# A change to a kernel

A Trainium2 kernel in Tile. Each change is traced through the code before it is run; then its result is given, and at the end why.

## The inputs

From the reference program:

~~~python
D_MODEL = 1024
BATCH = 1
SEQ = 512
DEPTH = 1
HEAD_DIM_A = 64
WIDTH_A = D_MODEL // 2
N_HEADS_A = WIDTH_A // HEAD_DIM_A
HEAD_DIM_B = 64
WIDTH_B = D_MODEL // 2
N_HEADS_B = WIDTH_B // HEAD_DIM_B
CONV_K = 5
CHUNK = 64
N_DIR = 2
N_GROUPS = 4
EXPERTS_PER_GROUP = 8
N_EXPERTS = N_GROUPS * EXPERTS_PER_GROUP
TOP_K = 2
D_EXPERT = D_MODEL // 4
N_MOD = 6
EPS = 1e-6
NEG_INF = -1e30
SPLIT_WIDTHS = (3 * WIDTH_A, WIDTH_A, 2 * N_DIR * N_HEADS_A,
                2 * WIDTH_B, WIDTH_B, WIDTH_B, 2 * N_DIR * N_HEADS_B, 2 * D_MODEL)
D_IN = sum(SPLIT_WIDTHS)
SPLIT_POINTS = tuple(sum(SPLIT_WIDTHS[: i + 1]) for i in range(len(SPLIT_WIDTHS) - 1))
DEPTH_2 = 2
MLA_HEADS = 4
QK_NOPE_DIM = 128
QK_ROPE_DIM = 64
QK_HEAD_DIM = QK_NOPE_DIM + QK_ROPE_DIM
V_HEAD_DIM = 128
Q_LORA_RANK = 256
KV_LORA_RANK = 128
ROPE_THETA = 10000.0
SB_HEADS = 4
SB_HEAD_DIM = 128
D_FF = 2816
CONV_WIDTH = 3
BLOCK_Q = 128
SUB = 16
N_SUB = BLOCK_Q // SUB
MLA_WIDTH = MLA_HEADS * V_HEAD_DIM
def setup_inputs(seed=0):
    out = dict(first_inputs(seed))
    for name, value in second_inputs(seed + 1).items():
        if name != "x":
            out[name + "_2"] = value
    return out
def setup_inputs(seed=0):
    import zlib
    import numpy as np
    out = dict(_drawn_inputs(seed))
    spreads = {}
    factors = {'ada_b': 5.421,
     'norm_mix_g': 8.0,
     'norm_ffn_g': 5.012,
     'gdn_norm_g': 8.0,
     'mlstm_i_bias': 31.403,
     'mlstm_f_bias': 2.734,
     'mlstm_norm_g': 8.0,
     'final_norm_g': 2.78,
     'g_norm1_2': 8.0,
     'b_in_2': 7.641,
     'g_q_lat_2': 8.0,
     'g_kv_lat_2': 8.0,
     'g_q_head_2': 8.0,
     'g_k_head_2': 8.0,
     'g_norm2_2': 6.512,
     'b_conv_2': 7.055}
    for name, (base, spread) in spreads.items():
        noise = np.random.default_rng([zlib.crc32(name.encode()), seed]).standard_normal(out[name].shape)
        drawn = base * np.exp(spread * noise) if base else spread * noise
        out[name] = __import__('jax').numpy.asarray(drawn.astype(out[name].dtype))
    for name, factor in factors.items():
        out[name] = (out[name] * factor).astype(out[name].dtype)
    return out
~~~

## The kernel

This version passes the check below. Parts that the changes do not touch are left out, as marked.

~~~python
import contextlib
import numpy as np
import concourse.bacc as bacc
import concourse.bass as bass
import concourse.tile as tile
from concourse import mybir
from concourse.bass_utils import run_bass_kernel_spmd
F32 = mybir.dt.float32
F32R = mybir.dt.float32r
BF16 = mybir.dt.bfloat16
I32 = mybir.dt.int32
U32 = mybir.dt.uint32
# ... lines 13 to 17 left out
P = 128
T = 512
D = 1024
KD = 8
EPS = 1e-6
NEG = -1.0e30
NMAIN, NEXT = 16, 16
NSLOT = NMAIN + NEXT
# ... lines 26 to 31 left out
def _consts():
    p = np.arange(P)
    same = (p[:, None] // 64) == (p[None, :] // 64)
    parts = [("ident", np.eye(P))]
    parts.append(("nrev", np.where(p[:, None] > p[None, :], -1.0, 0.0)))
# ... lines 37 to 41 left out
    parts.append(("rot", rot))
# ... lines 43 to 45 left out
    parts.append(("sel", sel.reshape(P, 64)))
    parts.append(("row32", np.broadcast_to((p % 32 == 0)[:, None], (P, P))))
    parts.append(("latn", np.where(p < 32, 1 / 256, 1 / 128)[:, None]))
    parts.append(("causal", np.where(p[None, :] <= p[:, None], 0.0, NEG)))
    inv = 1.0 / (np.float32(10000.0) ** (np.arange(32, dtype=np.float32) * np.float32(2.0 / 64)))
    parts.append(("freq", inv.astype(np.float32)[p % 32][:, None]))
# ... lines 52 to 56 left out
    parts += [
# ... lines 58 to 67 left out
    parts += [
# ... lines 69 to 76 left out
    for name, a in parts:
# ... lines 78 to 145 left out
class Build:
    def __init__(self, tc, I, O, order=None):
        self.tc, self.nc, self.I, self.O = tc, tc.nc, I, O
# ... lines 149 to 163 left out
    def mm(self, out, lhsT, rhs, start=True, stop=True):
        return self.nc.tensor.matmul(out, lhsT, rhs, start=start, stop=stop)
# ... lines 166 to 176 left out
    def dma(self, q, out, in_):
        return getattr(self.nc, q).dma_start(out, in_)
# ... lines 179 to 200 left out
    def setup(self, ctx):
        tc, nc = self.tc, self.nc
        self.gp = ctx.enter_context(tc.tile_pool(name="gp", bufs=1))
        self.ps = ctx.enter_context(tc.tile_pool(name="ps", bufs=1, space=PSUM))
        self.dp = ctx.enter_context(tc.tile_pool(name="dp", bufs=1, space=DRAM))
# ... lines 206 to 226 left out
    def pd(self, name="pd"):
        return self.ps.tile([P, T], F32, tag="d", bufs=self.ps_d, name=name)
    def pc(self, name="pc"):
        return self.ps.tile([P, T], F32, tag="c", bufs=self.ps_c, name=name)
# ... lines 231 to 270 left out
    def unit(self, key, sel):
# ... lines 272 to 281 left out
        return (i,) + self.ready.pop(i)
# ... lines 283 to 296 left out
    def _ahead(self, i):
        self._loads()
        while self.nsplit < len(self.order_in) and sum(s[0] != "raw" for _, s in self.order_in[i + 1:self.nsplit + 1]) <= self.w_ahead:
# ... lines 300 to 308 left out
            elif self.last[k] == j:
# ... lines 310 to 337 left out
    def fmu(self, key, sel, act, bank=None):
        ps = self.lead_ps.pop((key, sel), None)
        if ps is None:
            u = self.unit(key, sel)
            ps = (bank or self.pd)()
# ... lines 343 to 355 left out
    def lead_g(self, units, act, last=0):
        us = [self.unit(*u) for u in units]
        yield
        ps = [self.pd() for _ in us]
        nk = us[0][1].shape[1]
        def mm(i, k):
            self.mm3(ps[i], us[i][1][:, k, :], us[i][2][:, k, :], act[0][:, k, :], act[1][:, k, :], k == 0, k == nk - 1)
# ... lines 363 to 377 left out
    def ada(self, w, c, bias, out, groups, eng=None):
        for g in groups:
            ps = self.ps.tile([P, T], F32, tag="a", bufs=self.ps_a, name="pa")
            pend = None
            for j in range(9):
                if j < 8:
# ... lines 384 to 392 left out
                    else:
                        h = KD // 2
                        for k in range(h, KD):
                            self.act(t[:, k, :], t[:, k, :], AF.Copy, scale=c[:, k:k + 1])
# ... lines 397 to 411 left out
    def ada_first(self, w, c, bias, out, pool):
        r = pool.tile([P, KD, 32], F32, name="crep")
        self.nc.vector.tensor_copy(r, c.unsqueeze(2).to_broadcast([P, KD, 32]))
        pcol = self.ps.tile([P, T], F32, tag="a", bufs=self.ps_a, name="pa")
# ... lines 416 to 432 left out
    def rsqrt(self, v):
# ... lines 434 to 436 left out
        self.act(y, t, AF.Exp, scale=-0.5)
# ... lines 438 to 450 left out
    def stats_mm(self, ps, k, sq, w=None, n=KD - 1):
# ... lines 452 to 469 left out
        ps = self.pc("pn")
# ... lines 471 to 486 left out
        ps = self.pc(name)
# ... lines 488 to 490 left out
    def modulate(self, xs, rb, A, B, hi, lo, pool):
        nc = self.nc
        pend = None
        for k in range(KD + 1):
            if k < KD:
                t = pool.tile([P, T], F32, tag="md", bufs=4, name="md")
                self.tt(t, xs[k], rb, OP.mult)
                self.act(hi[:, k, :], t, AF.Identity, scale=A[:, k:k + 1], bias=B[:, k:k + 1])
# ... lines 499 to 502 left out
    def proj_norm(self, *args):
        with self.tc.tile_pool(name="pn", bufs=1, reuse_waits="tile") as pool:
            yield from self.proj_norm_in(pool, *args)
    def proj_norm_in(self, pool, units, act, x, gt, A, B, nxt):
# ... lines 507 to 511 left out
        st, pend = self.pc("pst"), None
# ... lines 513 to 519 left out
        pd = [self.pd() for _ in us]
        def mm(ps, u, a, c, ks):
            for k in ks:
                self.mm3(ps[:, c], u[1][:, k, :], u[2][:, k, :], a[0][:, k, c], a[1][:, k, c], k == 0, k == nk - 1)
        def resid(i, c):
            m = m0 + i
            self.stt(x[:, m, c], pd[i][:, c], gt[:, m:m + 1], x[:, m, c], OP.mult, OP.add)
# ... lines 527 to 552 left out
        def subs(n):
            while len(wait) > n:
                k, c, t = wait.pop(0)
                self.stt(lo[:, k, c], t, B[:, k:k + 1], hi[:, k, c].bitcast(F32), OP.add, OP.subtract)
        c, d = C
        for i in range(NL):
            mm(pd[i], us[i], act, c, range(nk))
# ... lines 560 to 567 left out
        for i in range(NL):
            mm(pd[i], us[i], act, d, range(nk))
# ... lines 570 to 574 left out
            elif i == 1:
# ... lines 576 to 583 left out
        pv = [self.pd() for _ in vs]
# ... lines 585 to 643 left out
    def tok_major(self, w, n0, evac, dim=KD):
# ... lines 645 to 647 left out
        for t in range(4):
            if t % 2 == 0:
                ps = self.pd(self.nm("tm"))
# ... lines 651 to 666 left out
    def conv5(self, ps, wname, nt, j, out):
        self.act(out, ps, AF.Copy, scale=self.vc(wname, 2 * nt + j))
# ... lines 669 to 672 left out
    def softplus(self, x, out, mx, tag):
# ... lines 674 to 677 left out
        self.act(e, c, AF.Exp, scale=-1.0)
# ... lines 679 to 692 left out
        ps = self.fm(*self.gate_unit, self.h)
# ... lines 694 to 780 left out
    def gdn_pre(self, qk, v, decay=None):
# ... lines 782 to 790 left out
        for j in range(4):
# ... lines 792 to 795 left out
            self.act(r, r, AF.Exp, scale=-0.5)
# ... lines 797 to 820 left out
    def gdn(self, g, mx, qk, v, Y, Tm, z_d, o_d, side=None, decay=None):
# ... lines 822 to 934 left out
        py = self.pc("pY")
# ... lines 936 to 941 left out
        for d in range(2):
            for par in range(2):
# ... lines 944 to 946 left out
                if par:
                    self.act(dst, src, AF.Copy, scale=-1.0)
# ... lines 949 to 1073 left out
        of = o.rearrange("p n h e -> p (n h) e")
        self.act(sq, of, AF.Square, scale=0.125)
# ... lines 1076 to 1090 left out
    def spill_fm(self, w, n0, nm, dram, conv=None, bias=None):
        for m in range(nm):
# ... lines 1093 to 1096 left out
            elif bias is not None:
                self.ts(st, ps, bias[:, m:m + 1], None, OP.add)
            elif m % 2:
# ... lines 1100 to 1114 left out
    def mlstm_gates(self, gp, mp):
# ... lines 1116 to 1169 left out
        for d in range(2):
            self.act(self.em[:, d], pev[:, d, :, 8 * d:8 * d + 8], AF.Exp, scale=-1.0)
# ... lines 1172 to 1184 left out
    def mlstm(self, mp, qk, v_d, o_d, oh, ol):
# ... lines 1186 to 1214 left out
        for i in range(len(steps) + 1):
# ... lines 1216 to 1229 left out
            if i > 0:
                f, a = steps[i - 1]
                r = rowt.pop(i - 1)
                if a == 0:
                    po = [[self.pc("pm") if hh == 0 else self.pd("pm") for _ in range(2)] for hh in range(2)]
# ... lines 1235 to 1240 left out
                if a == 3:
# ... lines 1242 to 1258 left out
                    out = self.mlstm_out(mp, f, hs, o_d, oh, ol)
# ... lines 1260 to 1267 left out
    def mlstm_out(self, mp, f, hs, o_d, oh, ol):
# ... lines 1269 to 1279 left out
        self.act(e, e, AF.Exp, scale=-1.0)
# ... lines 1281 to 1283 left out
        self.act(sq, hs, AF.Square, scale=0.125)
# ... lines 1285 to 1296 left out
        ps = self.pc("pht")
        for n in range(4):
            self.tr(ps[:, n * P:(n + 1) * P], hv[:, n], self.ident)
        self.act(oh[:, f, :], ps, AF.Copy)
        self.tt(ol[:, f, :], ps, oh[:, f, :].bitcast(F32), OP.subtract)
        yield 0.5
    def gate_loads(self, gate_d, c, pool, ahead=3):
        gt = {}
        def get(m):
# ... lines 1306 to 1309 left out
            self.act(gt[m], gt[m], AF.Tanh, scale=0.5)
# ... lines 1311 to 1319 left out
    def branch_a(self, w, act, ya, gate_d, pool, ahead=3):
        get = self.gate_loads(gate_d, 0, pool, ahead)
        for m in range(KD):
# ... lines 1323 to 1325 left out
            ps = self.pd()
# ... lines 1327 to 1330 left out
    def merge(self, w, act, ya, gate_d, dst, pool):
        get = self.gate_loads(gate_d, 1, pool)
        pend = None
        for m in range(KD):
# ... lines 1335 to 1337 left out
            ps = self.pd()
# ... lines 1339 to 1347 left out
    def merge_split(self, y, yh, yl):
        self.act(yh, y, AF.Copy, scale=0.5)
# ... lines 1350 to 1352 left out
        st, pend = self.pc("pst"), None
# ... lines 1354 to 1363 left out
    def route_start(self, xp, pool, xT, sh, sc, wrt):
# ... lines 1365 to 1381 left out
        self.plt = self.ps.tile([P, T], F32, tag="a", bufs=self.ps_a, name="plt")
# ... lines 1383 to 1388 left out
        def ready(k):
# ... lines 1390 to 1392 left out
            self.act(xa, xT[:, k, :], AF.Copy, scale=A[:, k:k + 1])
# ... lines 1394 to 1402 left out
            else:
                lt = pool.tile([36, T], F32, tag="xa", bufs=2, name="lt")
                self.act(lt, self.plt[0:36, :], AF.Copy)
                pl = self.pl = self.pd("plog")
# ... lines 1407 to 1412 left out
    def route(self, rp):
# ... lines 1414 to 1446 left out
        oh = t("oh", 2, 4, 32)
        for c, q in ((0, q1), (1, q2)):
            tt(oh[:, c].rearrange("p n (g e) -> p n g e", g=4), q.unsqueeze(2).to_broadcast([P, 4, 4, 8]), gb, OP.mult)
        tt(os[:, 0:4], oh[:, 0], oh[:, 1], OP.add)
        of = os.rearrange("p n e -> p (n e)")
# ... lines 1452 to 1480 left out
        tt(dots[0], oh, rk.unsqueeze(1).to_broadcast([P, 2, 4, 32]), OP.mult)
# ... lines 1482 to 1488 left out
        tt(dots[1], oh, row(L), OP.mult)
# ... lines 1490 to 1507 left out
        self.tab = self.mg.tile([P, 4, NSLOT], F32, name="tab")
# ... lines 1509 to 1513 left out
        ov, nx, st = t("ov", 32), self.mg.tile([P, 32], F32, name="nx"), self.mg.tile([P, 32], F32, name="nst")
# ... lines 1515 to 1526 left out
        tt(dots[0], oh, row(st), OP.mult)
        ts(fl, fl, 999.0, None, OP.add)
        red(cx, dots[0], axis=AX.X, op=OP.add)
        tt(cx, cx, fl, OP.add)
        self.ext_in = st, nx, cx, px
        nf = t("nf", NMAIN)
        ts(nf, cnt[:, 0:NMAIN], 64.0, None, OP.is_gt)
        self.stt(nf, cnt[:, NMAIN:2 * NMAIN], 64.0, nf, OP.is_gt, OP.max)
        self.need = self.mg.tile([P, NMAIN], I32, name="need")
        nc.vector.tensor_copy(self.need, nf)
    def table_rows(self, hc, hv):
        for c, eng in ((0, None), (1, self.nc.gpsimd)):
            s = slice(4 * c, 4 * c + 4)
            sh = [P, 4, 4, hc.shape[2]]
            self.tt(hv[:, s], hc[:, s].unsqueeze(2).to_broadcast(sh), self.vals[:, s].unsqueeze(3).to_broadcast(sh), OP.mult, eng=eng)
    def table(self, hp, hv, cols):
        pt = self.pc("ptab")
        n = 4 * hv.shape[3]
        for i in range(8):
            self.mm(pt[:, 0:n], hp[i // 4][:, i % 4], hv[:, i].rearrange("p a x -> p (a x)"), i == 0, i == 7)
        pv = pt[:, 0:n].rearrange("p (a x) -> p a x", a=4)
        self.ts(self.ids[:, cols], pv[:, 0, :], OOB, None, OP.add)
        self.nc.vector.tensor_copy(self.tab[:, :, cols], pv)
    def route_extra(self, scratch):
        nc = self.nc
        st, nx, cx, px = self.ext_in
        i128 = self.cc("iota128")
        hp = [a.rearrange("p (n x) -> p n x", n=4) for a in scratch[0:2]]
        for c in range(2):
            self.tt(hp[c], i128.unsqueeze(1).to_broadcast([P, 4, P]), px[:, c].unsqueeze(2).to_broadcast([P, 4, P]), OP.is_equal)
        hc = scratch[2][:, 0:8 * NEXT].rearrange("p (i x) -> p i x", i=8)
        hv = scratch[3][:, 0:32 * NEXT].rearrange("p (i a x) -> p i a x", i=8, a=4)
        self.tt(hc, i128[:, 0:NEXT].unsqueeze(1).to_broadcast([P, 8, NEXT]),
                cx.rearrange("p c n -> p (c n)").unsqueeze(2).to_broadcast([P, 8, NEXT]), OP.is_equal)
        self.table_rows(hc, hv)
        self.ext_in = st, nx, hp, hv, scratch
    def route_extra2(self):
        nc = self.nc
        st, nx, hp, hv, scratch = self.ext_in
        i128 = self.cc("iota128")
        self.table(hp, hv, slice(NMAIN, NSLOT))
        st, nx = [v[0:1, :].unsqueeze(1).to_broadcast([1, NEXT, 32]) for v in (st, nx)]
        col = i128[0:1, 0:NEXT].unsqueeze(2).to_broadcast([1, NEXT, 32])
        a, b = [v[0:1, 0:NEXT * 32].rearrange("p (x e) -> p x e", e=32) for v in scratch[0:2]]
        self.tt(a, st, col, OP.is_le)
        self.tt(b, st, nx, OP.add)
        self.tt(b, b, col, OP.is_gt)
        self.tt(a, a, b, OP.mult)
        self.tt(a, a, i128[0:1, 0:32].unsqueeze(1).to_broadcast([1, NEXT, 32]), OP.mult)
        ef = self.mg.tile([1, NEXT + 1], F32, name="xe")
        nc.vector.tensor_reduce(ef[:, 0:NEXT], a, axis=AX.X, op=OP.add)
        nc.vector.tensor_reduce(ef[:, NEXT:], self.ext_in[1][0:1, :], axis=AX.X, op=OP.add)
        self.ext = self.mg.tile([1, NEXT + 1], I32, name="moe_ext")
        nc.vector.tensor_copy(self.ext, ef)
    def gather(self, idx, i):
        x = self.xg[i % len(self.xg)]
        self.nc.gpsimd.indirect_dma_start(out=x, out_offset=None, in_=self.xa_d, in_offset=bass.IndirectOffsetOnAxis(ap=idx, axis=0),
                                          bounds_check=T - 1, oob_is_err=False)
        return x
    def moe_xt(self, mp, x):
        xt = mp.tile([P, KD, P], F32, tag="xt", bufs=2, name="xt")
        xv = x.rearrange("p (q k) -> p k q", k=KD)
        for b in range(2):
            ps = self.pc("pxt")
            for k in range(4):
                self.tr(ps[:, k * P:(k + 1) * P], xv[:, 4 * b + k, :], self.ident)
            self.tt(xt[:, 4 * b:4 * b + 4, :], ps.rearrange("p (k t) -> p k t", k=4),
                    self.b8[:, 4 * b:4 * b + 4].unsqueeze(2).to_broadcast([P, 4, P]), OP.add)
        return xt
    def moe_up(self, ps, xt, gu, k, parts):
        for i, r, n in parts:
            self.mm(ps[i][r:r + n, :], xt[:, k, r:r + n], gu[i][:, :, k, :], k == 0, k == KD - 1)
    def moe_act(self, s, ps, w, rows):
        self.act(s[rows], ps[rows, 0:256], AF.Silu)
        self.stt(s[rows], s[rows], w[rows], ps[rows, 256:512], OP.mult, OP.mult)
    def moe_st(self, mp, ss):
        n = len(ss)
        pt = self.pc("pst")
        for i, s in enumerate(ss):
            sv = s.rearrange("p (q k) -> p k q", k=2)
            for k in range(2):
                self.tr(pt[:, (2 * i + k) * P:(2 * i + k + 1) * P], sv[:, k, :], self.ident)
# ... lines 1609 to 1621 stand in the diff
                    part(k, narrow, False, False)
        part(1, wide, False, True)
        ys = []
        for py in pys:
            yh, yl = [mp.tile([P, T], F32R, tag="y", bufs=4, name=n) for n in ("yh", "yl")]
            self.act(yh, py, AF.Copy)
            self.tt(yl, py, yh.bitcast(F32), OP.subtract)
            ys.append((yh, yl))
        return ys
    def moe_hot(self, tok):
        oh = self.gp.tile([P, T], F32R, tag="sq", bufs=2, name="toh")
        self.ts(oh, self.tokens, tok, None, OP.is_equal)
        return oh
    def moe_back(self, y, oh, h, ks):
        for j in ks:
            k, s = 4 * h + j, slice(j * P, (j + 1) * P)
            ps = self.pc("pb")
            self.mm(ps, y[0][:, s], oh, True, False)
            self.mm(ps, y[1][:, s], oh, False, True)
            x = self.mx[:, k, :]
            self.stt(x, ps, self.mgt[:, k:k + 1], x, OP.mult, OP.add)
    def moe_ring(self, mw, wg, wu, wd, gu_bufs, dn_bufs):
        self.gus, self.dns = {}, {}
        def gu(e, _, eng):
            t = mw.tile([P, 2, KD, 256], F32, tag="gu", bufs=gu_bufs, name="gu")
            self.dma(eng, t[:, 0], wg[e].rearrange("(p k) f -> p k f", k=KD))
            self.dma(eng, t[:, 1], wu[e].rearrange("(p k) f -> p k f", k=KD))
            self.gus[e] = t
        def dn(e, h, eng):
            t = mw.tile([P, 2, T], F32, tag="dn", bufs=dn_bufs, name="dn")
            self.dma(eng, t, wd[e].rearrange("(p k) d -> p k d", k=2)[:, :, h * T:(h + 1) * T])
            self.dns[e, h] = t
        queue, n = [], [0, 0]
        for c in range(NMAIN + 1):
            for f, c_, h in ((gu, c, 0), (dn, c - 1, 0), (dn, c - 1, 1)):
                if 0 <= c_ < NMAIN:
                    for i in range(2):
                        queue.append((f, n[f is dn], c_ + 16 * i, h))
                        n[f is dn] += 1
        def pump(nu, nd, top=99, eng="sync"):
            while queue and top and queue[0][1] < (nd + dn_bufs if queue[0][0] is dn else nu + gu_bufs):
                f, _, e, h = queue.pop(0)
                f(e, h, eng)
                top -= 1
        return pump
    def moe_rows(self, mp):
        nc = self.nc
        self.xg = [mp.tile([P, D], F32, name=f"xg{i}") for i in range(3)]
        for x in self.xg:
            nc.gpsimd.memset(x, 0.0)
        self.sA = [self.gp.tile([P, 256], F32, tag="adacc", bufs=2, name=f"sa{i}") for i in range(2)]
        self.sB = [mp.tile([P, 256], F32, name=f"sb{i}") for i in range(2)]
        for i in range(2):
            nc.gpsimd.memset(self.sA[i][96:128] if i == 0 else self.sA[i][32:64], 0.0)
            nc.gpsimd.memset(self.sB[i][0:32] if i == 0 else self.sB[i][64:96], 0.0)
        self.zero = mp.tile([P, T], BF16, name="zero")
        nc.gpsimd.memset(self.zero, 0.0)
        self.tokens = mp.tile([P, T], F32, name="tokens")
        for i in range(4):
            self.ts(self.tokens[:, i * P:(i + 1) * P], self.cc("iota128"), i * P - OOB, None, OP.add, eng=nc.gpsimd)
    def moe(self, mp, pump, tab_d):
        tab, ids = self.tab, self.ids
        n = NMAIN
        rows = ((slice(0, 64), slice(64, 96)), (slice(32, 64), slice(64, 128))), ((slice(0, 32), slice(64, 128)), (slice(0, 64), slice(96, 128)))
        parts = ((((0, 0, 64), (1, 64, 64)), ((0, 64, 32), (1, 32, 32))), (((1, 0, 64), (0, 64, 64)), ((0, 0, 32), (1, 96, 32))))
        g, xt, ps, s, st, y, oh, need = {}, {}, {}, {}, {}, {}, {}, {}
# ... lines 1688 to 1744 stand in the diff
        ext = self.ext
        n = nc.values_load(ext[0:1, NEXT:NEXT + 1], min_val=0, max_val=NEXT)
        with tc.For_i(0, n, 1) as i:
            e = nc.sync.value_load(ext[0:1, bass.ds(i, 1)], min_val=0, max_val=31)
            gu = mw.tile([P, 2, KD, 256], F32, tag="gu", bufs=gu_bufs, name="gux")
            self.dma("sync", gu[:, 0], wg[bass.ds(e, 1)].rearrange("o (p k) f -> p (o k) f", k=KD))
            self.dma("sync", gu[:, 1], wu[bass.ds(e, 1)].rearrange("o (p k) f -> p (o k) f", k=KD))
            dn = [mw.tile([P, 2, T], F32, tag="dn", bufs=dn_bufs, name="dnx") for _ in range(2)]
            for h in range(2):
                self.dma("sync", dn[h], wd[bass.ds(e, 1)].rearrange("o (p k) d -> p (o k) d", k=2)[:, :, h * T:(h + 1) * T])
            tab = mp.tile([P, 4], F32, tag="tabx", bufs=1, name="tabx")
            self.dma("sync", tab, tab_d[:, :, bass.ds(i + NMAIN, 1)].rearrange("p c o -> p (c o)"))
            ids = mp.tile([P, 1], U32, tag="idsx", bufs=1, name="idsx")
            self.ts(ids, tab[:, 0:1], OOB, None, OP.add)
            w = mp.tile([P, 1], F32, tag="wx", bufs=1, name="wx")
            self.tt(w, tab[:, 1:2], tab[:, 2:3], OP.add)
            x = self.gather(ids, 0)
            self.act(x, x, AF.Copy, scale=tab[:, 3:4])
            xt = self.moe_xt(mp, x)
            ps = self.pd("pgx")
            for k in range(KD):
                self.moe_up([ps], xt, [gu], k, [(0, 0, P)])
            s = self.sA[0]
            self.moe_act(s, ps, w, slice(0, P))
            st = self.moe_st(mp, [s])
            ys = self.moe_down(mp, st, [[d] for d in dn], [(0, 0, P)])
            oh = self.moe_hot(tab[:, 0:1])
            for h in range(2):
                self.moe_back(ys[h], oh, h, range(4))
    def moe_block(self, xT, gt, wg, wu, wd, gu_bufs=6, dn_bufs=8):
        tc = self.tc
        self.mx, self.mgt = xT, gt
        tab_d = self.dp.tile([P, 4, NSLOT], F32, name="tab_d")
        with tc.tile_pool(name="mw", bufs=1, reuse_waits="tile") as mw, tc.tile_pool(name="mg", bufs=1, reuse_waits="tile") as mg:
            pump = self.moe_ring(mw, wg, wu, wd, gu_bufs, dn_bufs)
            pump(0, 0, 7)
            self.mg = mg
            self.moe_rows(mg)
            with tc.tile_pool(name="rp", bufs=1, reuse_waits="tile") as rp:
                self.route(rp)
            with tc.tile_pool(name="mp", bufs=1, reuse_waits="tile") as mp:
                self.moe(mp, pump, tab_d)
                self.moe_extra(mp, mw, wg, wu, wd, tab_d, gu_bufs, dn_bufs)
    def moe_end(self, xT, g, sc, sh):
        tc, nc = self.tc, self.nc
        gf = self.vc("g_fin")
        xs = [xT[:, k, :] for k in range(KD)]
        A = self.gain(g, sc)
        Ag = self.gp.tile([P, KD], F32, name="Ag")
        self.tt(Ag, A, gf, OP.mult)
        g2 = self.gp.tile([P, KD], F32, name="gfin2")
        self.tt(g2, gf, gf, OP.mult)
        w2 = self.gp.tile([P, 1], F32, name="gfin2d")
        self.ts(w2, g2[:, KD - 1:KD], 1.0 / D, None, OP.mult)
        with tc.tile_pool(name="md", bufs=1, reuse_waits="tile") as mc:
            s1, s2 = self.pc("pn"), self.pc("pn")
            sq = []
            for k in range(KD):
                q = mc.tile([P, T], F32, name=f"sqg{k}")
                if k % 2:
                    self.act(q, xs[k], AF.Square)
                else:
                    self.tt(q, xs[k], xs[k], OP.mult)
                sq.append(q)
            self.prime()
            for a, z in ((0, 4), (4, KD - 1)):
                for k in range(a, z):
                    self.stats_mm(s1, k, sq[k])
                for k in range(a, z):
                    self.stats_mm(s2, k, sq[k], g2[:, k:k + 1])
            p2 = self.pc("pn2")
            parts = [self.gp.tile([P, T], F32, tag="sq", bufs=2, name="part") for _ in range(2)]
            nc.vector.tensor_copy(parts[0], s1)
            self.act(parts[1], s2, AF.Copy)
            for i in range(2):
                self.stats_cols(p2, 8 * i, parts[i], sq[KD - 1], w2 if i else None)
            m = self.gp.tile([P, 2, 4], F32, name="m2")
            pv = p2[:, 0:16].rearrange("p (a i n) -> p i a n", a=2, i=2)
            nc.vector.tensor_copy(m, pv[:, 0])
            self.tt(m, m, pv[:, 1], OP.add)
# ... lines 1825 to 1871 left out
    def rms4(self, groups, scale):
        A = self.al
        n = 32 * len(groups)
        ps = self.pc("prr")
# ... lines 1876 to 1880 left out
        self.ts(v, ps[0:n], scale, EPS, OP.mult, OP.add)
        self.act(t, v, AF.Ln)
        self.act(y, t, AF.Exp, scale=-0.5)
# ... lines 1884 to 1891 left out
        ps = self.pc("pr4")
# ... lines 1893 to 1917 left out
    def mla(self, l, o):
# ... lines 1919 to 1924 left out
        with self.tc.tile_pool(name="al", bufs=1, reuse_waits="tile") as self.al:
            yield from self.mla_qkv(l, qn, qr, kn, kp, v)
        with self.tc.tile_pool(name="ae", bufs=1, reuse_waits="tile") as self.al:
# ... lines 1928 to 2018 left out
    def mla_attend(self, qn, qr, kn, kp, v, o):
# ... lines 2020 to 2022 left out
        for h in range(5):
            pp = []
            for n in range(4):
# ... lines 2026 to 2041 left out
                if pend is not None:
                    hp, es = pend
                    if n == 0:
                        po = self.pd("po")
# ... lines 2046 to 2062 left out
        ps = self.pc("prot")
# ... lines 2064 to 2068 left out
    def stick(self, q, k, v, o):
        nc, A = self.nc, self.ap
        pend = None
        for h in range(5):
            zs, ls = [], []
            acc = None
            if h < 4:
                for n in (3, 2, 1, 0):
# ... lines 2077 to 2082 left out
                    self.act(e[:, c:], e[:, c:], AF.Exp, scale=-1.0)
# ... lines 2084 to 2107 left out
            if pend is not None:
                hp, az = pend
                po = self.pd("pso")
# ... lines 2111 to 2116 left out
    def ffn(self, l, xT, gt, yh, yl, pool):
# ... lines 2118 to 2128 left out
        def half(i, which, between):
            j = i + NF * which
            ps = self.fm(*self.half_of(wu, 2816 * which, i), self.h)
            between()
            t = pool.tile([P, T], F32, tag="cv", bufs=4, name="cv")
            self.act(t, ps, AF.Identity, scale=self.vc(wc, 88 + j), bias=self.vc(bc, j))
# ... lines 2135 to 2163 left out
    def attention(self, l, fill_extra=None):
# ... lines 2165 to 2167 left out
        with tc.tile_pool(name="ap", bufs=1, reuse_waits="tile") as ap:
# ... lines 2169 to 2175 left out
            with tc.tile_pool(name="am", bufs=1, reuse_waits="tile") as am:
                self.ap = am
                fill = self.drive(self.mla(l, om), fill)
            with tc.tile_pool(name="as", bufs=1, reuse_waits="tile") as am:
# ... lines 2180 to 2187 left out
    def merged(self, l, gate_d, yh, yl, gt, xd, xT, A, B):
        tc, nc = self.tc, self.nc
        hi, lo = self.h
        with tc.tile_pool(name="my", bufs=1, reuse_waits="tile") as my:
# ... lines 2192 to 2218 left out
    def mixer(self, mod0, mod1, px):
        tc, nc, I, gp, dp = self.tc, self.nc, self.I, self.gp, self.dp
# ... lines 2221 to 2223 left out
        with tc.tile_pool(name="x0", bufs=1, reuse_waits="tile") as x0:
# ... lines 2225 to 2268 left out
        with tc.tile_pool(name="mb", bufs=1, reuse_waits="tile") as mb:
            with tc.tile_pool(name="ms", bufs=1, reuse_waits="tile") as ms:
# ... lines 2271 to 2274 left out
                with tc.tile_pool(name="mq", bufs=1, reuse_waits="tile") as mq:
# ... lines 2276 to 2281 left out
                with tc.tile_pool(name="mx", bufs=1, reuse_waits="tile") as mx:
# ... lines 2283 to 2303 left out
            oh, ol = [ph.enter_context(tc.tile_pool(name=n, bufs=1, side="right", reuse_waits="tile")).tile([P, 4, T], F32R, name=n)
# ... lines 2305 to 2309 left out
            with tc.tile_pool(name="mp", bufs=1, reuse_waits="tile") as mp:
                fill = self.chain(fill, self.branch_in(oa_d, hi, lo), place(), self.branch_a("wa", (hi[:, 0:4], lo[:, 0:4]), ya, mg_d, mp, 2))
                fill = self.drive(self.mlstm(mp, qk, v_d, o_d, oh, ol), fill)
                self.drain(fill)
        with tc.tile_pool(name="mr", bufs=1, reuse_waits="tile") as mr:
            with ph:
# ... lines 2316 to 2321 left out
                self.drain(self.merge("wb", (oh, ol), ya, mg_d, dst, mr))
# ... lines 2323 to 2331 left out
    def run(self, ctx):
        tc, nc, I, O = self.tc, self.nc, self.I, self.O
# ... lines 2334 to 2356 left out
        for l in range(2):
            mod = mods[1 + l]
            gate_d = self.attention(l, self.ada("ada1", c2, self.vc("ada_b1"), mods[1], (1, 2), self.nc.gpsimd) if l == 0 else None)
            with tc.tile_pool(name="yp", bufs=1, reuse_waits="tile") as yp:
                yh, yl = [yp.tile([P, KD, T], F32R, name=n) for n in ("fyh", "fyl")]
                with tc.tile_pool(name="xq", bufs=1, reuse_waits="tile") as xq:
# ... lines 2363 to 2372 left out
def _build(tc, I, O, order):
    with contextlib.ExitStack() as ctx:
        b = Build(tc, I, O, order)
        b.ps_d, b.ps_c, b.ps_a = 3, 4, 1
# ... lines 2377 to 2402 left out
    I = {k: nc.dram_tensor("in_" + k, v.shape, mybir.dt.from_np(v.dtype), kind="ExternalInput").ap() for k, v in arrays.items()}
# ... lines 2404 to 2408 left out
    nc, I, O = _dram(arrays)
# ... lines 2410 to 2415 left out
    nc, I, O = _dram(arrays)
# ... lines 2417 to 2420 left out
~~~

## The check

Each version is built for the chip and then run in the instruction-level simulator with its race detector on. The run must end, and the outputs must be finite and agree with the reference within bounds. A version can fail by a data race, a semaphore race, a deadlock, NaN or inf, wrong values, a read of memory that it has not written, or a refusal by the build. The simulator fills memory that was never written with NaN and refuses most reads of bytes that still belong to an earlier tile. Tile gives a tile its slot at its first write; tiles of one tag take their slots in the order in which the code first writes them, while other ready work may be reordered; a deadlock over slots is found when the kernel is built.

## Change 1, to the kernel above

~~~diff
--- before.py
+++ after.py
@@ -1609,13 +1609,15 @@
         st = self.gp.tile([P, T], F32, tag="mt", bufs=2, name="st").rearrange("p (k t) -> p k t", t=P)
         self.nc.vector.tensor_copy(st[:, 0:2 * n], pt[:, 0:2 * n * P].rearrange("p (k t) -> p k t", t=P))
         return st
-    def moe_down(self, mp, st, dn, wide, narrow=(), need=None):
+    def moe_down(self, mp, st, dn, wide, narrow=(), need=None, between=None):
         pys = [self.pc("py") for _ in dn]
         def part(k, parts, start, stop):
             for py, d in zip(pys, dn):
                 for i, r, n in parts:
                     self.mm(py[r:r + n], st[:, 2 * i + k, r:r + n], d[i][:, k, :], start, stop)
         part(0, wide, True, False)
+        if between is not None:
+            between()
         if narrow:
             with self.tc.If(need > 0):
                 for k in range(2):
@@ -1688,57 +1690,59 @@
         def scale(x):
             if x < n:
                 self.act(g[x], g[x], AF.Copy, scale=tab[:, 3, x:x + 1])
-        def start(x):
-            if x == 0:
-                scale(x)
+        def rows_of(x):
             xt[x] = self.moe_xt(mp, g.pop(x))
             if x + 3 < n:
                 g[x + 3] = self.gather(ids[:, x + 3:x + 4], x + 3)
             need[x] = self.nc.tensor.value_load(self.need[0:1, x:x + 1])
+        def banks(x):
             ps[x] = [self.pd("pgA"), self.pd("pgB") if x % 2 == 0 else self.ps.tile([P, T], F32, tag="a", bufs=self.ps_a, name="pgB")]
+            if x < 2:
+                for i, r, m in parts[x][1]:
+                    self.mm(ps[x][i][r:r + m, :], self.zero[:, 0:m], self.zero)
         def narrow(x):
-            with self.tc.If(need[x] > 0) as c:
+            with self.tc.If(need[x] > 0):
                 for k in range(KD):
                     self.moe_up(ps[x], xt[x], gus, k, parts[x % 2][1])
-            with c.Else():
-                for i, r, m in parts[x % 2][1]:
-                    self.mm(ps[x][i][r:r + m, :], self.zero[:, 0:m], self.zero)
         for x in range(3):
             g[x] = self.gather(ids[:, x:x + 1], x)
         pump(0, 0, eng="gpsimd")
-        start(0)
+        scale(0)
+        rows_of(0)
         scale(1)
         for x in range(n + 2):
             gus = [self.gus[x + 16 * i] for i in range(2)] if x < n else None
+            if x < n:
+                banks(x)
             for k in range(KD):
                 if x < n:
                     self.moe_up(ps[x], xt[x], gus, k, parts[x % 2][0])
                 if k == 1 and 0 < x <= n:
                     st[x - 1] = self.moe_st(mp, s.pop(x - 1))
-                for j in ((), range(k - 1, k), range(6, KD))[min(k, 1) + k // 7] if x > 1 else ():
-                    self.moe_back(y[x - 2][j // 4], oh[x - 2], j // 4, (j % 4,))
+                if k == 4 and x + 1 < n:
+                    rows_of(x + 1)
+                    scale(x + 2)
+                if k in (1, 4) and x > 1:
+                    self.moe_back(y[x - 2][k // 4], oh[x - 2], k // 4, range(4))
+            if 0 < x <= n:
+                c = x - 1
+                y[c] = self.moe_down(mp, st.pop(c), [[self.dns[c + 16 * e, h] for e in range(2)] for h in range(2)],
+                                     *parts[c % 2], need[c], (lambda: narrow(x)) if x < n else None)
+                oh[c] = self.moe_hot(tab[:, 0, c:c + 1])
+            elif x == 0:
+                narrow(0)
             if x < n:
-                narrow(x)
                 i = x % 2
                 s[x] = self.sA[i], self.sB[i]
                 for e in range(2):
                     for r in rows[i][e]:
                         self.moe_act(s[x][e], ps[x][e], tab[:, 1 + e, x:x + 1], r)
                 del ps[x], xt[x]
-            if x + 1 < n:
-                start(x + 1)
-            if x + 2 < n:
-                scale(x + 2)
             if x == 0:
                 self.route_extra([mp.tile([P, T], F32, tag="y", bufs=4, name="xs") for _ in range(4)])
             if x == 1:
                 self.route_extra2()
                 self.dma("scalar", tab_d, tab)
-            if 0 < x <= n:
-                c = x - 1
-                y[c] = self.moe_down(mp, st.pop(c), [[self.dns[c + 16 * e, h] for e in range(2)] for h in range(2)],
-                                     *parts[c % 2], need[c])
-                oh[c] = self.moe_hot(tab[:, 0, c:c + 1])
             pump(2 * (x + 1), 4 * x)
     def moe_extra(self, mp, mw, wg, wu, wd, tab_d, gu_bufs, dn_bufs):
         nc, tc = self.nc, self.tc
~~~

### Trace

1. The diff, in order.
   - `moe_down` gains `between`, called after `part(0, wide, True, False)`. It touches the two `py` banks (tag "c") and whatever the callback touches.
   - `start` is split into `rows_of` (tags "xt" and "c", `g`, `need`) and `banks` (tags "d" and "a").
   - The zero matmuls move from `c.Else()` in `narrow` to `banks`, under `if x < 2`.
   - `rows_of(x + 1)` and `scale(x + 2)` move to `k == 4`. `moe_back` runs at k = 1 and k = 4, four banks at a time.
   - `moe_down` moves ahead of `moe_act`, `route_extra` and `route_extra2`, with `narrow(x)` as the callback (tags "y" and "c").

2. Names and closures. Does `lambda: narrow(x)` see a late `x` or `gus`? The lambda is called inside the same trip, and `gus` is set at the top of that trip. Trip 0 runs `narrow(0)` through the `elif`. Trip 16 passes None and `parts[15 % 2]`. Trip 17 runs only `moe_back` on `y[15]`. This closes.

3. Gathers and xt. Before the loop: `scale(0)`, `rows_of(0)` (reads xg0, then regathers it for token set 3), `scale(1)`. Trip 0 at k = 4: `rows_of(1)` takes the scaled `g[1]`, then `scale(2)`. Trip 7: `rows_of(8)` takes `g[8]`, scaled in trip 6. Trip 14: `rows_of(15)`, and `scale(16)` does nothing. Every row tile is scaled once before its transposes. With "xt" bufs=2, `xt[x+1]` takes the slot of `xt[x-1]`, whose last reader `narrow(x-1)` stands in trip x-1. Both orders hold.

4. Tag "c" (4 slots). Trip x asks for `pst` (k=1), four `pb` (k=1), two `pxt` and four `pb` (k=4), then two `py`. Each of the earlier ones is drained by its own DVE work. The two `py` stay live across `narrow(x)`, which opens no "c" tile. No slot has to be freed by an instruction that waits on these. The open `py` groups are in other banks than `ps[x]`, so a `start` in `narrow` cannot clear their written-bits.

5. Tag "y" (4 slots). Trip 0 gives all four to the `xs` scratch in `route_extra`. In trip 1 `moe_down` now writes four `yh`/`yl` tiles ahead, in the code, of `route_extra2`, which still reads `hp`, `hv` and rewrites `scratch[0:2]`. Is this a circular wait? First writes in tag order are xs, then y, which agrees with the code. The y writes wait for release of xs. That release needs the `ptab` matmuls and the DVE work of `route_extra2`. `ptab` is a "c" tile after the two `py`: two slots are held by `py`, and `pst` and `pxt` are drained, so `ptab` has a slot. None of `route_extra2` reads y, and no If stands between those y writes and `route_extra2`. As ready work it may be placed ahead of the waiting copies, so no cycle is shown. The risk is an order forced by the scheduler that no printed line imposes.

6. Tags "d" (3) and "a" (1). x = 0 takes two "d"; x = 1 one "d" and "a"; x = 2 two "d" again. `ps[x-2]` is read by `moe_act` in trip x-2 and `ps[x-1]` in trip x-1, both before `banks(x)`. Slots suffice without a cycle.

7. Writers of the rows that `moe_act` reads. For even x, wide is `(0, 0, 64), (1, 64, 64)`: pgA rows 0:64 and pgB rows 64:128. Narrow is `(0, 64, 32), (1, 32, 32)`: pgA 64:96 and pgB 32:64. The readers are `rows[0]`: pgA 0:64 and 64:96, pgB 32:64 and 64:128. So the narrow quadrants are read on every trip, unconditionally, by `self.act(s[rows], ps[rows, 0:256], AF.Silu)` and the `stt`. For odd x wide is pgB 0:64 and pgA 64:128, and narrow is pgA 0:32 and pgB 96:128, read the same way.

8. Who writes the narrow quadrants when `need[x]` is 0? Trips 0 and 1: the zero matmuls in `banks`, [32, 512] each; if `need` is positive the narrow group's k = 0 matmul starts afresh and overwrites. Trip 2: `if x < 2` is false, and `with self.tc.If(need[x] > 0)` has no Else. pgA rows 64:96 and pgB rows 32:64 then get no write under the new tile. The wide matmuls write other quadrants; a wide `start` clears only its own quadrants' bits and writes no data to these. The Trainium skill's PSUM page says that clearing touches bits, not bytes, so the old bytes simply remain.

9. Is `need` really 0 for some x from 2 to 15? `nf` is 1 only where `cnt[x]` or `cnt[x+16]` exceeds 64. Two picks for 512 tokens give 1024 assignments over 32 experts, a mean of 32. All fourteen pairs exceeding 64 would take at least 14 × 65 = 910 of the 1024, an extreme skew. A zero is nearly certain among them.

10. Would stale bytes spoil the values? With finite old contents, the unused rows should have weight 0 in `tab`; the table's filling lines are left out. So arithmetic alone would probably hide it. Memory ownership does not: the bytes in trip 2 were last written for `ps[0]` (or another earlier tile of tag "d"), and `moe_act` reads them as part of `ps[2]`. The check refuses most reads of bytes that still belong to an earlier tile.

11. `moe_down` by contrast: wide covers all 128 rows of each `py` before the optional narrow part adds to them, so its If without Else leaves no unwritten row. `pgx` in the extra loop is written over all 128 rows.

12. Weighing. The slot question of "y" stays open only as a possibility. The unwritten narrow quadrants are met at the first x ≥ 2 with `need` 0, on every schedule. The forecast is a refused stale PSUM read in `moe_act`; the remaining doubt is how fine the ownership tracking is across a branch not taken.

Verdict before the run: it reads memory that it has not written, or goes out of bounds (chance of passing: 25 in 100).

### Result

The version deadlocked.

~~~text
DeadlockException: Deadlock detected!
Tile yh_6699 (needed by I-6701, InstActivation from kernel.py::163) is waiting for a slot of tag 'y' of pool 'mp' (bufs=4); all of that tag's slots are held by xs_6598, xs_6599, yh_6695, yl_6696.
Tile dn_6879 (needed by I-6880, InstDMACopy from kernel.py::178) is waiting for a slot of tag 'dn' (without tag= or offset=, a tile's tag is its name) of pool 'mw' (bufs=8); all of that tag's slots are held by dn_6505, dn_6507, dn_6509, dn_6511, dn_6735, dn_6737, dn_6739, dn_6741.
If the tiles on a line above must be live at the same time, raise bufs= for their tag or give some of them another tag.
  line 2421, in kernel: with tile.TileContext(nc) as tc:
~~~

## Trying a fix

Step 5 raised this wait and then dismissed it. The count of tag "y" (bufs=4): `route_extra` takes all four slots as `xs`; two become free for `yh_6695` and `yl_6696`, so the second half's `yh_6699` needs a slot of `xs_6598` or `xs_6599`, likely `scratch[0:2]`. Their last uses, as `hp` and then `a` and `b`, stand in `route_extra2`, which the change left below `moe_down` in trip 1. So a first write precedes in code the uses that must free its slot; why ready work did not overtake it, the message does not show. `dn_6879`, from trip 2's `pump`, likely waits behind it. A repair must end the use of `xs` before `moe_down` writes y. Calling `route_extra2` just ahead of it does so without more SBUF; raising bufs would take space.

~~~diff
--- before.py
+++ after.py
@@ -1725,4 +1725,6 @@
                 if k in (1, 4) and x > 1:
                     self.moe_back(y[x - 2][k // 4], oh[x - 2], k // 4, range(4))
+            if x == 1:
+                self.route_extra2()
             if 0 < x <= n:
                 c = x - 1
@@ -1742,5 +1744,4 @@
                 self.route_extra([mp.tile([P, T], F32, tag="y", bufs=4, name="xs") for _ in range(4)])
             if x == 1:
-                self.route_extra2()
                 self.dma("scalar", tab_d, tab)
             pump(2 * (x + 1), 4 * x)
~~~

All uses of the four `xs` now precede the first y write, so their release depends on nothing behind `yh_6699`. `ptab` precedes the two `py` in tag "c" and is drained before them; `tab_d` is still stored after the table is filled. The doubt is step 8: from trip 2 on, a zero `need` leaves narrow quadrants unwritten under the new tile, and the deadlock hid whether the simulator refuses that read. Chance of passing: 50 in 100.

The patched version read memory that it had not written, or went out of bounds.

~~~text
RuntimeError: Attempt to read data for psum tensor pgA_6749 (id: 297) accessed memory that's potentially conflicting with
  - pgA_6533 (line 228, 
~~~

### A second try, on top of the first

The deadlock is gone, so the first cause holds; the fault of step 8, which it hid, now shows. The message, cut after `line 228, `, names `pgA_6749`, read where bytes may conflict with `pgA_6533`. By their order these are likely the `pgA` of trips 2 and 0. In trip 2 `moe_act` reads pgA rows 64:96 and pgB rows 32:64; wide covers pgA 0:64 and pgB 64:128, and `narrow` writes the rest only where `need` is positive. The change dropped the Else and kept zeros under `if x < 2`, so a skipped branch leaves bytes of an earlier tile. Odd trips from 3 lack pgA 0:32 and pgB 96:128 likewise. Each new pair needs its zeros: `banks` can write them on every trip, outside any branch, by `parts[x % 2]`.

~~~diff
--- before.py
+++ after.py
@@ -1698,7 +1698,6 @@
         def banks(x):
             ps[x] = [self.pd("pgA"), self.pd("pgB") if x % 2 == 0 else self.ps.tile([P, T], F32, tag="a", bufs=self.ps_a, name="pgB")]
-            if x < 2:
-                for i, r, m in parts[x][1]:
-                    self.mm(ps[x][i][r:r + m, :], self.zero[:, 0:m], self.zero)
+            for i, r, m in parts[x % 2][1]:
+                self.mm(ps[x][i][r:r + m, :], self.zero[:, 0:m], self.zero)
         def narrow(x):
             with self.tc.If(need[x] > 0):
~~~

Every row that `moe_act` reads is now written under its own tile, whichever way the branch goes. Trips 0 and 1 keep the same instructions; later trips repeat their form. Where `need` is positive, the k = 0 narrow matmul starts afresh over the zeros, in quadrants that wide does not touch. The zeros add first writes to no new tag, only earlier ones to tags "d" and "a". A later fault, hidden so far, is the main doubt. Chance of passing: 80 in 100.

The patched version passed the check.

Two runs bear the cure out: the `route_extra2` move ended the deadlock, and zeros on every trip ended the stale read; the patched version was not run on a chip. The second try gives up `if x < 2`; an Else in `narrow`, as before the change, would also write those rows when `need` is 0, but that was not run. No run shows that the stale rows change an output: step 10 expects weight 0 for them, and the lines that fill the table are left out. One phrase, "is drained before them", claims too much: tag "c" has four slots, and no printed line makes both `py` wait for `ptab`. "A repair must end the use of `xs`" is too strong as well, since the message also offers a larger bufs or another tag.

## Why change 1 failed

The message gives the first rule: a tile waits until a slot of its tag is given up. Before the change `moe_down` stood below `route_extra2`, so every use of `xs` was written ahead of the first `yh`.

The second rule comes from the check: for most reads, each row read must be written under its own tile, since a new tile does not inherit its slot's old bytes. The Else in `narrow` had supplied that on every trip whose `need` is 0.

On a chip. The build stops while the instructions are being ordered, so no program exists and nothing reaches a chip.

The trace in hindsight. Step 5 went wrong. It posed the right question about "y" and closed it with "it may be placed ahead of the waiting copies, so no cycle is shown". That took it for granted that all of `route_extra2` would run first.

Step 4 looked at tag "c" alone and left out that the second `py` is read by a copy that waits on "y", so that bank stays held as well.

Steps 8 to 10 were right about the read: once the deadlock was gone, the next run stopped at a conflicting read of `pgA`. Step 12 ranked that fault first, although a slot deadlock is found at build, before any read.

To carry over. When a change moves a block that first writes tiles of a full tag above the last use of that tag's current holders, count the slots, and where the engines' order is fixed, as by `tc.manual_schedule()`, treat the later-written release as a likely deadlock. A deadlock at build can also hide a bad read, so keep that finding open.
